# A change to a kernel

A Trainium2 kernel in Tile for eight cores. Each change is traced through the code before it is run; then its result is given, and at the end why.

## The inputs

From the reference program:

~~~python
D_MODEL = 1024
BATCH = 1
SEQ = 1024
DEPTH = 1
MEM_LEN = 256
N_MLSTM_HEADS = 4
MLSTM_HEAD_DIM = 128
MLSTM_WIDTH = N_MLSTM_HEADS * MLSTM_HEAD_DIM
CONV_WIDTH = 4
MLSTM_CHUNK = 128
N_DIFF_HEADS = 4
DIFF_QK_DIM = 64
DIFF_V_DIM = 2 * DIFF_QK_DIM
DIFF_WIDTH = N_DIFF_HEADS * DIFF_V_DIM
Q_BLOCK = 128
N_MEM_HEADS = 4
MEM_HEAD_DIM = 128
MEM_WIDTH = N_MEM_HEADS * MEM_HEAD_DIM
MIX_WIDTH = MLSTM_WIDTH + DIFF_WIDTH + MEM_WIDTH
IN_WIDTHS = (MLSTM_WIDTH, MLSTM_WIDTH, MLSTM_WIDTH,
             2 * N_DIFF_HEADS * DIFF_QK_DIM, 2 * N_DIFF_HEADS * DIFF_QK_DIM, DIFF_WIDTH, DIFF_WIDTH,
             MEM_WIDTH, MEM_WIDTH)
IN_WIDTH = 4608
NORM_EPS = 1e-6
kernel_name = 'hybrid_mlstm_diffattn_memxattn'
_first_inputs = setup_float32
_narrow_inputs = setup_float32
~~~

The reference program's inputs, by name, type and shape, before any split over the cores:

~~~text
x: bfloat16 [1, 1024, 1024]
mem: bfloat16 [1, 256, 1024]
norm_g: bfloat16 [1, 1024]
w_in: bfloat16 [1, 1024, 4608]
conv_w: bfloat16 [1, 4, 512]
conv_b: bfloat16 [1, 512]
wq_m: bfloat16 [1, 4, 128, 128]
wk_m: bfloat16 [1, 4, 128, 128]
wv_m: bfloat16 [1, 4, 128, 128]
w_if: bfloat16 [1, 1536, 8]
b_if: bfloat16 [1, 8]
mnorm_g: bfloat16 [1, 512]
skip_m: bfloat16 [1, 512]
lam_q1: bfloat16 [1, 64]
lam_k1: bfloat16 [1, 64]
lam_q2: bfloat16 [1, 64]
lam_k2: bfloat16 [1, 64]
dnorm_g: bfloat16 [1, 512]
mem_norm_g: bfloat16 [1, 1024]
w_mem_kv: bfloat16 [1, 1024, 1024]
w_out: bfloat16 [1, 1536, 1024]
final_g: bfloat16 [1024]
~~~

## The kernel

This version passes the check below. Parts that the changes do not touch are left out, as marked.

~~~python
from collections import deque
from concourse import mybir, bass
from concourse.libnrt import PhysicalAddress, get_dma_mask_from_physical, logical_to_physical_core_id
from concourse.masks import make_identity
BF = mybir.dt.bfloat16
F32 = mybir.dt.float32
ALU = mybir.AluOpType
ACTF = mybir.ActivationFunctionType
AX = mybir.AxisListType
ENG = mybir.EngineType
GROUPS = [list(range(8))]
NEG = -1.0e30
EPS = 1e-6
HF = (slice(0, 512), slice(512, 1024))
def input_shard_spec():
    return {"x": (None, ("core_a", "core_b", "hbm"), None)}
def bc(ap, shape):
    return ap.to_broadcast(shape)
class Ctx:
    pass
class Banks:
    def __init__(self, nc, ps, wsb, hT):
        self.nc, self.ps, self.wsb, self.hT, self.q = nc, ps, wsb, hT, deque()
    def bank(self, name, shape=(128, 512), dt=F32):
        return self.ps.tile(list(shape), dt, name=name, tag="b", bufs=8)
    def add(self, cost, fn):
        self.q.append((cost, fn))
    def fill(self, t):
        while self.q and t > 0:
            cost, fn = self.q.popleft()
            fn()
            t -= cost
    def projB(self, i, evac, name):
        for hf in range(2):
            box = []
            def step(k, hf=hf, box=box):
                if k == 0:
                    box.append(self.bank("%s%d" % (name, hf)))
                self.nc.tensor.matmul(box[0][:], self.wsb[:, i, k], self.hT[:, k, HF[hf]], start=(k == 0), stop=(k == 7))
            for k in range(8):
                self.add(0.263, lambda k=k, step=step: step(k))
            self.add(0, lambda hf=hf, box=box: evac(hf, box[0]))
    def projA(self, i, evac, name):
        for g in range(2):
            box = []
            def step(c, k, g=g, box=box):
                if not box:
                    box.append(self.bank("%s%d" % (name, g), (128, 4, 128)))
                t0 = (4 * g + c) * 128
                self.nc.tensor.matmul(box[0][:, c], self.hT[:, k, t0:t0 + 128], self.wsb[:, i, k],
                                      start=(k == 0), stop=(k == 7))
            for c in range(4):
                for k in range(8):
                    self.add(0.066, lambda c=c, k=k, step=step: step(c, k))
            self.add(0, lambda g=g, box=box: evac(g, box[0]))
    def silu2(self, i, th, z, name):
        def evac(h, p):
            self.nc.scalar.activation(out=th[:, HF[h]], in_=p[:], func=ACTF.Tanh, scale=0.5)
            self.nc.vector.scalar_tensor_tensor(out=z[:, HF[h]], in0=th[:, HF[h]], scalar=1.0, in1=p[:],
                                                op0=ALU.add, op1=ALU.mult)
        self.projB(i, evac, name)
def kernel(tc, ins, outs):
    nc = tc.nc
    out = outs[0]
    pid = nc.partition_id()
    SYNC_DEP = mybir.DependencyInfo(mybir.DependencyClass.Sync, mybir.DependencyReason.DATA)
# ... lines 67 to 82 stand in the diff
        hcol = head * 128
        wsb = sb([128, 5, 8, 128], BF, "wsb")
        w_in = ins["w_in"][0]
        def load_w(i):
            if i == 3:
                off = hcol + (1 - role) * 512 + 3072
            elif i == 4:
                off = hcol + 4096
            else:
                off = hcol + role * 1536 + 512 * i
            return nc.sync.dma_start(out=wsb[:, i], in_=rows(w_in[:, bass.ds(off, 128)], 8))
        load_w(0)
        wm = sb([128, 3, 128], BF, "wm")
        for j, n in enumerate(("wq_m", "wk_m", "wv_m")):
            nc.sync.dma_start(out=wm[:, j], in_=ins[n][0][bass.ds(head, 1), :, :].rearrange("o d e -> d (o e)"))
        wif = sb([128, 3, 8], BF, "wif")
        nc.sync.dma_start(out=wif[:], in_=ins["w_if"][0].rearrange("(j c) g -> c j g", c=512)[bass.ds(hcol, 128)])
        warm = sb([128, 2], F32, "warm")
        nc.vector.memset(warm[:], 1.0)
        nc.scalar.activation(out=warm[:, 0:1], in_=warm[:, 1:2], func=ACTF.Sqrt)
        ident = sb([128, 128], BF, "ident")
# ... lines 104 to 112 stand in the diff
        nc.gpsimd.affine_select(out=maskT[:], in_=maskT[:], compare_op=ALU.is_ge, fill=NEG, base=0,
                                pattern=[[1, 128]], channel_multiplier=-1)
# ... lines 115 to 162 stand in the diff
                    nc.vector.tensor_tensor(out=mine[:, sl], in0=xT[c][:],
                                            in1=bc(gT_[:, sl].unsqueeze(2), [128, 2, 128]), op=ALU.mult)
# ... lines 165 to 216 stand in the diff
                for k, hf in [(k, hf) for k in range(6) for hf in range(2)] + [(6, 0), (7, 0), (6, 1), (7, 1)]:
                    nc.tensor.matmul(xp[hf][:], wsb[:, 0, k], hT[:, k, HF[hf]], start=(k == 0), stop=(k == 7))
                nc.scalar.copy(p0[:, 4:516], xp[0][:])
                nc.vector.tensor_copy(p0[:, 516:1028], xp[1][:])
        def after_bcast(dma):
            tc.add_manual_dep(dma.ins, trig0.ins.name, SYNC_DEP, reason="queue behind gather")
            return dma
        after_bcast(load_w(1))
        w_out_sb = sb([128, 12, 1024], BF, "w_out_sb")
        fgb = sb([128, 1024], BF, "fgb")
        def load_tail(trig):
            ds = [nc.sync.dma_start(out=w_out_sb[:, 4 * i:4 * i + 4], in_=rows(ins["w_out"][0][i * 512:(i + 1) * 512, :], 4))
                  for i in (2, 0, 1)]
            ds.append(nc.sync.dma_start(out=fgb[:], in_=ins["final_g"][:].unsqueeze(0).to_broadcast([128, 1024])))
            for d in ds:
                tc.add_manual_dep(d.ins, trig.ins.name, SYNC_DEP, reason="queue order")
        yT = sb([128, 8, 128], BF, "yT")
        yall = sb([128, 8, 128], BF, "yall")
        nc.gpsimd.memset(recv[:], 0.0)
# ... lines 236 to 279 stand in the diff
                rank = arm.logical % 8
                phys = lambda r: logical_to_physical_core_id(arm.logical - rank + r, arm.node_id_4, trn_type="TRN2")
                d = phys(0)
                pa = PhysicalAddress.from_phys(d)
                if rank != 0:
                    cc.remote_dma(yy[:, rank], yo[:], remote_sem=cc.sems[0], pid=pa.pnc, routing_id=pa.rid,
                                  dma_engine_mask=get_dma_mask_from_physical(arm.pa.phys, d))
                else:
                    n = sum(bin(get_dma_mask_from_physical(phys(r), d)).count("1") for r in range(1, 8))
                    cc.wait_entry_barrier(synchronizes=[yy[:]])
                    cc.wait_inc(cc.sems[0], n, acquire=[yy[:]])
        with tc.If(pid == 0):
# ... lines 292 to 307 stand in the diff
    g.after_bcast(g.load_w(3))
    g.after_bcast(g.load_w(2))
    ones_bf = sb([128, 128], BF, "ones_bf")
    nc.gpsimd.memset(ones_bf[:], 1.0)
    onesf = sb([128, 128], F32, "onesf")
    nc.gpsimd.memset(onesf[:], 1.0)
    zf = sb([128, 128], F32, "zf")
    nc.gpsimd.memset(zf[:], 0.0)
# ... lines 316 to 329 stand in the diff
    qT = sb([128, 1024], BF, "qT")
    kT = sb([128, 1024], BF, "kT")
    scb = sb([128, 8, 128], BF, "scb")
# ... lines 333 to 336 left out
    qcT = sb([128, 1024], BF, "qcT")
# ... lines 338 to 347 left out
    def q_rows(lhs, rhs, evac, name):
        for h in range(2):
            def go(h=h):
                p = bank("%s%d" % (name, h), (128, 4, 128))
                for c in range(4):
                    mm(p[:, c], lhs(4 * h + c), rhs(4 * h + c), start=True, stop=True)
                evac(h, p)
            add(0.27, go)
    def q_cols(w, src, evac, name):
        for hf in range(2):
            def go(hf=hf):
                p = bank("%s%d" % (name, hf))
                mm(p[:], w, src[:, HF[hf]], start=True, stop=True)
                evac(hf, p)
            add(0.263, go)
    def act_copy(dst, scale=1.0):
        return lambda h, p: nc.scalar.activation(out=dst(h), in_=p[:], func=ACTF.Copy, scale=scale)
    def dve_copy(dst, scale=1.0):
        return lambda h, p: nc.vector.tensor_scalar(dst(h), p[:], scale, None, ALU.mult)
    with tc.manual_schedule(engines={ENG.PE, ENG.Activation, ENG.DVE}):
        B.projA(1, lambda h, p: nc.scalar.activation(out=tho[:, 4 * h:4 * h + 4], in_=p[:], func=ACTF.Tanh, scale=0.5), "om_ps")
        fill(0.7)
        cv = []
        for hf in range(2):
            p = bank("cv%d" % hf)
            cv.append(p)
            mm(p[:], g.prm[:], g.brow[:], start=True, stop=False)
            for j in range(4):
                mm(p[:], g.diagw[:, j], xm[:, 1 + j + hf * 512:1 + j + hf * 512 + 512], start=False, stop=(j == 3))
        for hf in range(2):
# ... lines 378 to 419 stand in the diff
                t0 = (i * 2 + c) * 128
                mm(p[:, c], qcT[:, t0:t0 + 128], kmT[:], start=True, stop=True)
            nc.vector.tensor_reduce(out=mxn[:, i * 2:i * 2 + 2], in_=p[:], axis=AX.X, op=ALU.max, negate=True)
            for c in range(2):
                nc.gpsimd.tensor_scalar(dgm[:, 2 * i + c], ident[:], mxn[:, 2 * i + c:2 * i + c + 1], 1.0, ALU.mult, ALU.mult)
# ... lines 425 to 460 stand in the diff
        nc.vector.tensor_tensor_scan(out=Lm[:], data0=zf[0:8, :], data1=uT_ps[:], initial=0.0, op0=ALU.max, op1=ALU.max)
        cmx = sb([8, 128], F32, "cmx")
        nc.vector.tensor_copy(cmx[:], bc(Lm[:, 127:128], [8, 128]))
        fill(0.8)
        cm_ps = bank("cm_ps", (128, 8))
        mm(cm_ps[:], cmx[:], identf[0:8, 0:8], start=True, stop=True)
        nc.vector.tensor_tensor_scan(out=R_[:, 1:9], data0=zf[:, 0:8], data1=cm_ps[:], initial=0.0, op0=ALU.max, op1=ALU.max)
        fill(0.35)
# ... lines 469 to 477 stand in the diff
        nc.vector.tensor_tensor(out=E[:, 1], in0=R_[:, 0:8], in1=R_[:, 1:9], op=ALU.subtract)
# ... lines 479 to 499 stand in the diff
        def kv(lo, hi):
            for c in range(lo, hi):
                mm(kvp[c // 3][:, c % 3], kn[:, c], vw[:, c], start=True, stop=True)
        def cf(c):
            k = kvp[c // 3][:, c % 3]
            if c == 0:
                nc.vector.tensor_copy(Cf[:, 0], k)
            else:
                nc.vector.scalar_tensor_tensor(out=Cf[:, c], in0=Cf[:, c - 1], scalar=dec[:, c:c + 1], in1=k,
                                               op0=ALU.mult, op1=ALU.add)
            nc.gpsimd.tensor_copy(Cb[:, c], Cf[:, c])
        def w_go(h):
            nc.vector.tensor_tensor(out=W[:, 4 * h:4 * h + 4], in0=scb[:, 4 * h:4 * h + 4], in1=D[:, 4 * h:4 * h + 4], op=ALU.mult)
        def mst_go(a, hf):
            st = bank("mst%d_%d" % (a, hf))
            mm(st[:], kmT[:, a * 128:(a + 1) * 128], qcT[:, HF[hf]], start=True, stop=False)
            mm(st[:], ones_bf[:], dgm[:].rearrange("p c t -> p (c t)")[:, HF[hf]], start=False, stop=True)
            nc.scalar.activation(out=pT[:, a, HF[hf]], in_=st[:], func=ACTF.Exp)
        def av_go(c0):
            cs = range(c0, min(c0 + 3, 8))
            n = len(cs)
            p = bank("oc%d" % c0, (128, 3, 129))
            for c in cs:
                for a in range(2):
                    mm(p[:, c - c0], pT[:, a, c * 128:(c + 1) * 128], vm[:, a], start=(a == 0), stop=(a == 1))
            nc.vector.reciprocal(rdc[:, c0:c0 + n], p[:, 0:n, 128])
            for c in cs:
                nc.scalar.activation(out=ocn[:, c], in_=p[:, c - c0, 0:128], func=ACTF.Copy, scale=rdc[:, c:c + 1])
        def oct_go():
            p = bank("ocT", (128, 8, 128), BF)
            for c in range(8):
# ... lines 531 to 558 stand in the diff
        hj = sb([128, 128], F32, "hj")
        for c0 in (0, 3, 6):
            cs = range(c0, min(c0 + 3, 8))
            n = len(cs)
            np_ = bank("np%d" % c0, (128, 3, 129))
            ip_ = bank("ip%d" % c0, (128, 3, 129))
            for c in cs:
                mm(np_[:, c - c0], W[:, c], va[:, c], start=True, stop=True)
            for c in cs:
                if c:
                    mm(ip_[:, c - c0], qT[:, c * 128:(c + 1) * 128], Cb[:, c - 1], start=True, stop=True)
            nc.scalar.copy(nd[:, c0:c0 + n], np_[:, 0:n])
            fill(1.2)
            for c in cs:
                if c:
                    nc.vector.scalar_tensor_tensor(out=nd[:, c], in0=ip_[:, c - c0], scalar=gT[:, c:c + 1], in1=nd[:, c],
                                                   op0=ALU.mult, op1=ALU.add)
# ... lines 576 to 587 left out
        nc.vector.scalar_tensor_tensor(out=hs[:, 3], in0=hs[:, 1], scalar=1.0 / 128, in1=hs[:, 3], op0=ALU.mult, op1=ALU.add)
        nc.vector.tensor_tensor(out=rd[:, 2], in0=s_, in1=s_, op=ALU.mult)
        nc.vector.scalar_tensor_tensor(out=rd[:, 2], in0=rd[:, 2], scalar=0.25, in1=hs[:, 3], op0=ALU.mult, op1=ALU.mult)
        nc.vector.tensor_scalar(rd[:, 2], rd[:, 2], 0.0, EPS, ALU.max, ALU.add)
        nc.scalar.activation(out=rd[:, 3], in_=rd[:, 2], func=ACTF.Sqrt)
        nc.gpsimd.tensor_scalar(sx[:], xcv[:], mgh[:, 1:2], 1.0, ALU.mult, ALU.mult)
        nc.vector.reciprocal(rd[:, 4], rd[:, 3])
        nc.vector.scalar_tensor_tensor(out=rd[:, 5], in0=rd[:, 4], scalar=0.5, in1=s_, op0=ALU.mult, op1=ALU.mult)
        yn = sb([128, 8, 128], BF, "yn")
        yp = [bank("yp%d" % h, (128, 4, 128), BF) for h in range(2)]
        for c in range(8):
            nc.vector.tensor_scalar(yn[:, c], ht[:, c], hs[:, 2, c:c + 1], rd[:, 5, c:c + 1], ALU.subtract, ALU.mult)
            nc.tensor.transpose(yp[c // 4][:, c % 4], yn[:, c], ident[:])
        t1 = sb([128, 1024], BF, "t1")
        yTf = yT[:].rearrange("p c t -> p (c t)")
        for hf in range(2):
# ... lines 604 to 615 stand in the diff
        nc.sync.dma_start(out=lv[:, j], in_=ins[n][:, :].to_broadcast([128, 64]))
    g.after_bcast(g.load_w(2))
    g.after_bcast(g.load_w(4))
# ... lines 619 to 622 left out
    dg = sb([128, 1], F32, "dg")
    mask = sb([128, 128], BF, "mask")
    nc.gpsimd.memset(mask[:], 0.0)
    nc.gpsimd.affine_select(out=mask[:], in_=mask[:], compare_op=ALU.is_ge, fill=NEG, base=0,
                            pattern=[[-1, 128]], channel_multiplier=1)
    va = sb([128, 8, 129], BF, "vda")
    nc.gpsimd.memset(va[:, :, 128:129], 1.0)
# ... lines 630 to 637 left out
    def S(j):
# ... lines 639 to 675 left out
    def A(j):
# ... lines 677 to 680 left out
        nc.vector.reciprocal(rdn[:, j], o[:, :, 128])
        nc.vector.tensor_scalar(rdn[:, j, 1:2], rdn[:, j, 1:2], nlam, None, ALU.mult)
        nc.scalar.activation(out=od[:, j], in_=o[:, 0, 0:128], func=ACTF.Copy, scale=rdn[:, j, 0:1])
        nc.vector.scalar_tensor_tensor(out=od[:, j], in0=o[:, 1, 0:128], scalar=rdn[:, j, 1:2], in1=od[:, j],
                                       op0=ALU.mult, op1=ALU.add)
        nc.vector.scalar_tensor_tensor(out=dj[:], in0=od[:, j], scalar=1.0, in1=od[:, j],
                                       op0=ALU.mult, op1=ALU.mult, accum_out=oss[:, 0, j:j + 1])
    g_mask = mask[:]
    with tc.manual_schedule(engines={ENG.PE, ENG.Activation, ENG.DVE}):
        for m in range(2):
            nc.vector.tensor_scalar(Q[m][half[m], :], p0[half[m], 4:1028], 0.125, None, ALU.mult)
        def k_ev(h, p):
            nc.vector.tensor_copy(K[0][half[0], HF[h]], p[half[0], :])
            nc.scalar.copy(K[1][half[1], HF[h]], p[half[1], :])
        B.projB(1, k_ev, "k_ps")
        fill(100)
        for j in range(2):
            nc.vector.tensor_tensor(out=lp[:, j], in0=lv[:, 2 * j], in1=lv[:, 2 * j + 1], op=ALU.mult)
# ... lines 699 to 705 stand in the diff
        S(1)
        fill(1.2)
        M(0)
        S(2)
        M(1)
        fill(100)
        B.silu2(4, thc, zc, "zc_ps")
        B.silu2(3, thz, zd, "zd_ps")
        for j in range(8):
            if j + 3 < 8:
                S(j + 3)
# ... lines 717 to 719 left out
            fill(0.8)
            if j:
                A(j - 1)
            fill(0.4)
        fill(100)
# ... lines 725 to 731 stand in the diff
        nc.vector.reciprocal(oss[:, 3], oss[:, 2])
        on = sb([128, 8, 128], BF, "on")
        op = [bank("op%d" % h, (128, 4, 128), BF) for h in range(2)]
        for j in range(8):
            nc.vector.tensor_scalar(on[:, j], od[:, j], oss[:, 3, j:j + 1], None, ALU.mult)
            nc.tensor.transpose(op[j // 4][:, j % 4], on[:, j], ident[:])
        yTf = yT[:].rearrange("p c t -> p (c t)")
# ... lines 739 to 741 stand in the diff
~~~

## The check

Each version is built for the chip and then run in the instruction-level simulator with its race detector on. The run must end, and the outputs must be finite and agree with the reference within bounds. A version can fail by a data race, a semaphore race, a deadlock, NaN or inf, wrong values, a read of memory that it has not written, or a refusal by the build. The simulator fills memory that was never written with NaN and refuses most reads of bytes that still belong to an earlier tile. Tile gives a tile its slot at its first write; tiles of one tag take their slots in the order in which the code first writes them, while other ready work may be reordered; a deadlock over slots is found when the kernel is built. The race detector takes semaphore waits and drains, with what follows from them, as order. Queue order serves between TensorE's matmuls and transposes, except in the row-tile case below; on another engine it does not order a compute instruction's write after an earlier compute instruction's read, whatever the distance. It also counts as data races, when nothing orders them, two engines on one PSUM bank and 32-partition quadrant, reads included; two matmuls from different row tiles of one tiling mode into one bank and quadrant; and two Pool instructions in which different Q7 cores both read or both write the same 16 partitions, the cores being counted from each operand's start partition. A wait on an engine's compute instruction covers its earlier compute instructions. Most reads of SBUF or PSUM bytes last written under another tensor's name are refused, padding included.

## Change 1, to the kernel above

~~~diff
--- before.py
+++ after.py
@@ -67,16 +67,17 @@
     def rows(ap, k):
         return ap.rearrange("(k p) c -> p k c", p=128)
     g = Ctx()
-    with tc.sbuf_pool(name="pool", bufs=1) as pool:
+    with tc.sbuf_pool(name="pool", bufs=1) as pool, tc.psum_pool(name="ps", bufs=1) as ps:
         def sb(shape, dt, name):
             return pool.tile(shape, dt, name=name)
         xs = sb([128, 1024], BF, "xs")
         nc.sync.dma_start(out=xs[:], in_=ins["x"][0])
         mem = sb([128, 2, 1024], BF, "mem")
         nc.sync.dma_start(out=mem[:], in_=ins["mem"][0].rearrange("(a p) d -> p a d", p=128))
-        prg = sb([8, 128], BF, "prg")
-        nc.scalar.dma_start(out=prg[:], in_=ins["norm_g"][0].rearrange("(k p) -> k p", p=128))
-        prm = sb([16, 128], BF, "prm")
+        prg = sb([16, 128], BF, "prg")
+        nc.scalar.dma_start(out=prg[0:8, :], in_=ins["norm_g"][0].rearrange("(k p) -> k p", p=128))
+        nc.scalar.dma_start(out=prg[8:16, :], in_=ins["mem_norm_g"][0].rearrange("(k p) -> k p", p=128))
+        prm = sb([8, 128], BF, "prm")
         nc.vector.memset(prm[:], 0.0)
         role = pid // 4
         head = pid % 4
@@ -104,9 +105,8 @@
         make_identity(nc, ident[:])
         identf = sb([128, 128], F32, "identf")
         nc.gpsimd.tensor_copy(identf[:], ident[:])
-        nc.gpsimd.dma_start(out=prm[0:8, :], in_=ins["mem_norm_g"][0].rearrange("(k p) -> k p", p=128))
-        nc.gpsimd.dma_start(out=prm[8:12, :], in_=ins["conv_w"][0][:, bass.ds(hcol, 128)])
-        for r, n in ((12, "mnorm_g"), (13, "skip_m"), (14, "dnorm_g"), (15, "conv_b")):
+        nc.gpsimd.dma_start(out=prm[0:4, :], in_=ins["conv_w"][0][:, bass.ds(hcol, 128)])
+        for r, n in ((4, "mnorm_g"), (5, "skip_m"), (6, "dnorm_g"), (7, "conv_b")):
             nc.gpsimd.dma_start(out=prm[r:r + 1, :], in_=ins[n][:, bass.ds(hcol, 128)])
         maskT = sb([128, 128], BF, "maskT")
         nc.vector.memset(maskT[:], 0.0)
@@ -115,48 +115,52 @@
         junk = sb([128, 1024], F32, "junk")
         ssa = sb([128, 4], F32, "ssa")
         xn = sb([128, 1024], BF, "xn")
-        gT_ = sb([128, 8], F32, "gT_")
+        gT_ = sb([128, 16], F32, "gT_")
         mine = sb([128, 8, 128], BF, "mine")
         hT = sb([128, 8, 1024], BF, "hT")
         hT4 = hT[:].rearrange("p k (r t) -> p k r t", t=128)
-        prmT = sb([128, 16], F32, "prmT_sb")
+        prmT = sb([128, 8], F32, "prmT_sb")
         mss = sb([128, 6], F32, "mss")
         memT = sb([128, 8, 256], BF, "memT")
         mn = [sb([128, 1024], BF, "mn%d" % a) for a in range(2)]
         wT = sb([128, 3, 128], BF, "wT")
         wg = sb([128, 2, 16], BF, "wg")
         diagw = sb([128, 4, 128], BF, "diagw")
-        brow = sb([16, 512], BF, "brow")
+        brow = sb([8, 512], BF, "brow")
         mgh = sb([128, 2], F32, "mgh")
         p0 = sb([128, 1028], BF, "p0")
         Q = [sb([128, 1024], BF, "Q%d" % m) for m in range(2)]
         K = [sb([128, 1024], BF, "K%d" % m) for m in range(2)]
         nmz = sb([128, 8, 128], BF, "nmz")
-        recv = sb([16, 1024], F32, "recv")
+        recv = sb([128, 8, 16], F32, "recv")
         ycall = sb([128, 8, 128], BF, "ycall")
         half = (slice(0, 64), slice(64, 128))
-        with tc.psum_pool(name="ps0", bufs=1) as ps0, tc.manual_schedule(engines={ENG.PE, ENG.Activation, ENG.DVE}):
-            B = Banks(nc, ps0, wsb, hT)
+        B = Banks(nc, ps, wsb, hT)
+        with tc.manual_schedule(engines={ENG.PE, ENG.Activation, ENG.DVE}):
             nc.scalar.activation(out=junk[:, 0:512], in_=xs[:, 0:512], func=ACTF.Square, accum_out=ssa[:, 0:1])
             nc.vector.scalar_tensor_tensor(out=junk[:, 512:], in0=xs[:, 512:], scalar=1.0, in1=xs[:, 512:],
                                            op0=ALU.mult, op1=ALU.mult, accum_out=ssa[:, 1:2])
             nc.vector.tensor_scalar(ssa[:, 1:2], ssa[:, 1:2], 1.0 / 1024, EPS, ALU.mult, ALU.add)
             nc.scalar.activation(out=ssa[:, 2:3], in_=ssa[:, 0:1], func=ACTF.Sqrt, scale=1.0 / 1024, bias=ssa[:, 1:2])
             nc.vector.reciprocal(ssa[:, 3:4], ssa[:, 2:3])
-            pg_ps = B.bank("pg_ps", (128, 8), BF)
-            nc.tensor.transpose(pg_ps[:], prg[:], ident[0:8, 0:8])
+            pg_ps = B.bank("pg_ps", (128, 16), BF)
+            nc.tensor.transpose(pg_ps[:], prg[:], ident[0:16, 0:16])
             nc.scalar.copy(gT_[:], pg_ps[:])
             wps = B.bank("wps")
+            def warm_pe(n, wps=wps):
+                for _ in range(n):
+                    nc.tensor.matmul(wps[:], ident[:], xs[:, 0:512], start=True, stop=True)
             for hf in range(2):
                 nc.vector.tensor_scalar(xn[:, HF[hf]], xs[:, HF[hf]], ssa[:, 3:4], None, ALU.mult)
-            for _ in range(4):
-                nc.tensor.matmul(wps[:], ident[:], xs[:, 0:512], start=True, stop=True)
+            warm_pe(4)
             xT = []
             for c in range(4):
                 p = B.bank("xT%d" % c, (128, 2, 128), BF)
                 for k in range(2):
                     nc.tensor.transpose(p[:, k], xn[:, (2 * c + k) * 128:(2 * c + k + 1) * 128], ident[:])
                 xT.append(p)
+            for a in range(2):
+                nc.scalar.activation(out=junk[:], in_=mem[:, a], func=ACTF.Square, accum_out=mss[:, a:a + 1])
             with tc.collective(replica_groups=GROUPS, shared_outs=[hT[:]], sems=4) as cc:
                 for c in range(4):
                     sl = slice(2 * c, 2 * c + 2)
@@ -165,52 +169,45 @@
                     inc = cc.remote_dma_broadcast_einops(hT4[:, sl], mine[:, sl], remote_sem=cc.sems[c],
                                                          repeat="R p k f -> S p k R f")
                 trig0 = cc.triggers[0]
-                pt_ps = B.bank("prmT", (128, 16), BF)
-                nc.tensor.transpose(pt_ps[:], prm[:], ident[0:16, 0:16])
-                nc.scalar.copy(prmT[:], pt_ps[:])
-                for a in range(2):
-                    nc.scalar.activation(out=junk[:], in_=mem[:, a], func=ACTF.Square, accum_out=mss[:, a:a + 1])
+                wT_ps = B.bank("wT_ps", (128, 3, 128), BF)
+                for j in range(3):
+                    nc.tensor.transpose(wT_ps[:, j], wm[:, j], ident[:])
                 nc.vector.tensor_scalar(mss[:, 0:2], mss[:, 0:2], 1.0 / 1024, EPS, ALU.mult, ALU.add)
                 nc.scalar.activation(out=mss[:, 2:4], in_=mss[:, 0:2], func=ACTF.Sqrt)
+                nc.scalar.copy(wT[:], wT_ps[:])
                 nc.scalar.activation(out=warm[:, 0:1], in_=warm[:, 1:2], func=ACTF.Tanh)
                 nc.vector.reciprocal(mss[:, 4:6], mss[:, 2:4])
                 for a in range(2):
                     nc.vector.tensor_scalar(mn[a][:], mem[:, a], mss[:, 4 + a:5 + a], None, ALU.mult)
-                for j in range(4):
-                    nc.vector.tensor_scalar(diagw[:, j], ident[:], prmT[:, 8 + j:9 + j], 0.5, ALU.mult, ALU.mult)
-                nc.vector.tensor_scalar(mgh[:], prmT[:, 12:14], 0.5, None, ALU.mult)
-                nc.vector.tensor_scalar(brow[:], bc(identf[0:16, 15:16], [16, 512]), 0.5, None, ALU.mult)
                 nc.vector.memset(wg[:], 0.0)
                 nc.vector.memset(p0[:, 0:4], 0.0)
-                for m in range(2):
-                    o = half[1 - m]
-                    nc.vector.memset(Q[m][o, :], 0.0)
-                wT_ps = B.bank("wT_ps", (128, 3, 128), BF)
-                for j in range(3):
-                    nc.tensor.transpose(wT_ps[:, j], wm[:, j], ident[:])
-                nc.scalar.copy(wT[:], wT_ps[:])
-                for _ in range(4):
-                    nc.tensor.matmul(wps[:], ident[:], xs[:, 0:512], start=True, stop=True)
+                nc.vector.tensor_scalar(brow[:], bc(identf[0:8, 7:8], [8, 512]), 0.5, None, ALU.mult)
                 wg_ps = B.bank("wg_ps", (128, 2, 8))
                 nc.tensor.matmul(wg_ps[:, 0], wT[:, 0], wif[:, 0], start=True, stop=False)
                 nc.tensor.matmul(wg_ps[:, 0], wT[:, 1], wif[:, 1], start=False, stop=True)
                 nc.tensor.matmul(wg_ps[:, 1], wT[:, 2], wif[:, 2], start=True, stop=True)
-                for j in range(2):
-                    nc.scalar.copy(wg[:, j, 0:8].rearrange("p (s a) -> p a s", a=2), wg_ps[:, j].rearrange("p (a s) -> p a s", a=2))
-                for m in range(2):
-                    o = half[1 - m]
-                    nc.gpsimd.memset(K[m][o, :], 0.0)
-                    nc.gpsimd.memset(K[m][o.start:o.start + 1, :], 1.0)
-                nc.gpsimd.memset(nmz[:], 0.0)
-                mps = []
+                warm_pe(2)
                 for a in range(2):
                     mp = B.bank("mp%d" % a, (128, 8, 128), BF)
                     for k in range(8):
                         nc.tensor.transpose(mp[:, k], mn[a][:, k * 128:(k + 1) * 128], ident[:])
                     nc.vector.tensor_tensor(out=memT[:, :, a * 128:(a + 1) * 128], in0=mp[:],
-                                            in1=bc(prmT[:, 0:8].unsqueeze(2), [128, 8, 128]), op=ALU.mult)
-                for _ in range(2):
-                    nc.tensor.matmul(wps[:], ident[:], xs[:, 0:512], start=True, stop=True)
+                                            in1=bc(gT_[:, 8:16].unsqueeze(2), [128, 8, 128]), op=ALU.mult)
+                for j in range(2):
+                    nc.scalar.copy(wg[:, j, 0:8].rearrange("p (s a) -> p a s", a=2), wg_ps[:, j].rearrange("p (a s) -> p a s", a=2))
+                pt_ps = B.bank("prmT", (128, 8), BF)
+                nc.tensor.transpose(pt_ps[:], prm[:], ident[0:8, 0:8])
+                nc.scalar.copy(prmT[:], pt_ps[:])
+                warm_pe(2)
+                for j in range(4):
+                    nc.vector.tensor_scalar(diagw[:, j], ident[:], prmT[:, j:j + 1], 0.5, ALU.mult, ALU.mult)
+                nc.vector.tensor_scalar(mgh[:], prmT[:, 4:6], 0.5, None, ALU.mult)
+                for m in range(2):
+                    o = half[1 - m]
+                    nc.gpsimd.memset(Q[m][o, :], 0.0)
+                    nc.gpsimd.memset(K[m][o, :], 0.0)
+                    nc.gpsimd.memset(K[m][o.start:o.start + 1, :], 1.0)
+                nc.gpsimd.memset(nmz[:], 0.0)
                 for c in range(4):
                     cc.wait_inc(cc.sems[c], inc, acquire=[hT4[:, 2 * c:2 * c + 2]])
                 xp = [B.bank("p0_ps%d" % hf) for hf in range(2)]
@@ -236,44 +233,53 @@
         nc.gpsimd.memset(ycall[:], 0.0)
         for n, v in list(locals().items()):
             setattr(g, n, v)
-        with tc.collective(replica_groups=GROUPS, shared_outs=[recv[:], ycall[:]], sems=2) as cc:
+        nc.gpsimd.memset(yall[:], 0.0)
+        with tc.collective(replica_groups=GROUPS, shared_outs=[recv[:], ycall[:], yall[:]], sems=4) as cc:
             g.cc = cc
+            def send_y(r):
+                cc.remote_dma_broadcast_einops(yall[:], yT[:], remote_sem=cc.sems[r], rearrange="R f S t -> S f R t")
+            def wait_y():
+                cc.wait_inc(cc.sems[1], 16, acquire=[ycall[:]])
+                cc.wait_inc(cc.sems[2], 8, acquire=[yall[:, 4:8]])
+                cc.wait_inc(cc.sems[3], 8, acquire=[yall[:, 0:4]])
+            g.send_y, g.wait_y = send_y, wait_y
             with tc.If(pid < 4) as cmp:
-                with tc.sbuf_pool(name="mpool", bufs=1) as ap, tc.psum_pool(name="mps", bufs=1) as aps:
-                    mlstm_arm(tc, nc, ins, g, ap, aps)
+                with tc.sbuf_pool(name="mpool", bufs=1) as ap:
+                    mlstm_arm(tc, nc, ins, g, ap)
             with cmp.Else():
                 cc.wait_inc(cc.sems[0], 8, acquire=[recv[:]])
-                with tc.sbuf_pool(name="dpool", bufs=1) as ap, tc.psum_pool(name="dps", bufs=1) as aps:
-                    diff_arm(tc, nc, ins, g, ap, aps)
-        with tc.collective(replica_groups=GROUPS, shared_outs=[yall[:]], sems=1) as cc:
-            inc = cc.remote_dma_broadcast_einops(yall[:], yT[:], remote_sem=cc.sems[0], rearrange="R f S t -> S f R t")
-            cc.wait_inc(cc.sems[0], inc, acquire=[yall[:]])
-        with tc.psum_pool(name="ps1", bufs=1) as ps:
-          yc = sb([128, 4, 128], BF, "yc")
-          nc.vector.tensor_tensor(out=yc[:], in0=ycall[:, 0:4], in1=ycall[:, 4:8], op=ALU.mult)
-          po = ps.tile([128, 2, 512], F32, name="po")
-          for hf in range(2):
-              nc.tensor.matmul(po[:, hf], ident[:], xs[:, hf * 512:(hf + 1) * 512], start=True, stop=False)
-          for r in range(4):
-              for hf in range(2):
-                  nc.tensor.matmul(po[:, hf], yc[:, r], w_out_sb[:, 8 + r, hf * 512:(hf + 1) * 512], start=False, stop=False)
-          for hf in range(2):
-              for r in range(8):
-                  nc.tensor.matmul(po[:, hf], yall[:, r], w_out_sb[:, r, hf * 512:(hf + 1) * 512], start=False, stop=(r == 7))
-          ss2 = sb([128, 5], F32, "ss2")
-          for hf in range(2):
-              nc.scalar.activation(out=junk[:, hf * 512:(hf + 1) * 512], in_=po[:, hf], func=ACTF.Square,
-                                   accum_out=ss2[:, hf:hf + 1])
-              if hf == 0:
-                  nc.vector.tensor_scalar(ss2[:, 2:3], ss2[:, 0:1], 1.0 / 1024, EPS, ALU.mult, ALU.add)
-          nc.scalar.activation(out=ss2[:, 3:4], in_=ss2[:, 1:2], func=ACTF.Sqrt, scale=1.0 / 1024, bias=ss2[:, 2:3])
-          nc.vector.reciprocal(ss2[:, 4:5], ss2[:, 3:4])
-          yo = sb([128, 1024], BF, "yo")
-          yo2 = sb([128, 512], BF, "yo2")
-          nc.scalar.activation(out=yo2[:], in_=po[:, 1], func=ACTF.Copy, scale=ss2[:, 4:5])
-          nc.vector.scalar_tensor_tensor(out=yo[:, 0:512], in0=po[:, 0], scalar=ss2[:, 4:5], in1=fgb[:, 0:512],
-                                         op0=ALU.mult, op1=ALU.mult)
-          nc.vector.tensor_tensor(out=yo[:, 512:], in0=yo2[:], in1=fgb[:, 512:], op=ALU.mult)
+                with tc.sbuf_pool(name="dpool", bufs=1) as ap:
+                    diff_arm(tc, nc, ins, g, ap)
+        with tc.manual_schedule(engines={ENG.PE, ENG.Activation, ENG.DVE}):
+            yc = sb([128, 4, 128], BF, "yc")
+            nc.vector.tensor_tensor(out=yc[:], in0=ycall[:, 0:4], in1=ycall[:, 4:8], op=ALU.mult)
+            po = [B.bank("po%d" % hf) for hf in range(2)]
+            wps2 = B.bank("wps2")
+            for hf in range(2):
+                nc.tensor.matmul(po[hf][:], ident[:], xs[:, HF[hf]], start=True, stop=False)
+            warm_pe(4, wps2)
+            for r in range(4):
+                for hf in range(2):
+                    nc.tensor.matmul(po[hf][:], yc[:, r], w_out_sb[:, 8 + r, HF[hf]], start=False, stop=False)
+            for r in range(4, 8):
+                for hf in range(2):
+                    nc.tensor.matmul(po[hf][:], yall[:, r], w_out_sb[:, r, HF[hf]], start=False, stop=False)
+            warm_pe(4, wps2)
+            for hf in range(2):
+                for r in range(4):
+                    nc.tensor.matmul(po[hf][:], yall[:, r], w_out_sb[:, r, HF[hf]], start=False, stop=(r == 3))
+            ss2 = sb([128, 6], F32, "ss2")
+            pf = sb([128, 1024], F32, "pf")
+            nc.scalar.activation(out=junk[:, HF[0]], in_=po[0][:], func=ACTF.Square, accum_out=ss2[:, 0:1])
+            nc.vector.tensor_tensor(out=pf[:, HF[0]], in0=po[0][:], in1=fgb[:, HF[0]], op=ALU.mult)
+            nc.vector.tensor_scalar(ss2[:, 2:3], ss2[:, 0:1], 1.0 / 1024, EPS, ALU.mult, ALU.add)
+            nc.scalar.activation(out=junk[:, HF[1]], in_=po[1][:], func=ACTF.Square, accum_out=ss2[:, 1:2])
+            nc.scalar.activation(out=ss2[:, 3:4], in_=ss2[:, 1:2], func=ACTF.Sqrt, scale=1.0 / 1024, bias=ss2[:, 2:3])
+            nc.vector.tensor_tensor(out=pf[:, HF[1]], in0=po[1][:], in1=fgb[:, HF[1]], op=ALU.mult)
+            nc.vector.reciprocal(ss2[:, 4:5], ss2[:, 3:4])
+            yo = sb([128, 1024], BF, "yo")
+            nc.scalar.activation(out=yo[:, HF[0]], in_=pf[:, HF[0]], func=ACTF.Copy, scale=ss2[:, 4:5])
+            nc.vector.tensor_scalar(yo[:, HF[1]], pf[:, HF[1]], ss2[:, 4:5], None, ALU.mult)
         yy = sb([128, 8, 1024], BF, "yy")
         with tc.collective(replica_groups=GROUPS, shared_outs=[yy[:]], sems=1) as cc:
             for arm in tc.SwitchCoreId([mybir.EngineType.Pool], n=128):
@@ -292,16 +298,16 @@
             nc.scalar.dma_start(out=out[0, 0:128, :], in_=yo[:])
             nc.sync.dma_start(out=out[0, 128:512, :].rearrange("(r p) f -> p r f", p=128), in_=yy[:, 1:4])
             nc.scalar.dma_start(out=out[0, 512:1024, :].rearrange("(r p) f -> p r f", p=128), in_=yy[:, 4:8])
-def mlstm_arm(tc, nc, ins, g, pool, ps):
+def mlstm_arm(tc, nc, ins, g, pool):
     cc = g.cc
     sb = lambda shape, dt, name: pool.tile(shape, dt, name=name)
     ident, identf, maskT, wm, wg, memT, mgh = g.ident, g.identf, g.maskT, g.wm, g.wg, g.memT, g.mgh
     recv, yT, ycall, hT, xm = g.recv, g.yT, g.ycall, g.hT, g.p0
     SC = 128.0 ** -0.5
-    B = Banks(nc, ps, g.wsb, hT)
+    B = g.B
     bank, add, fill, mm = B.bank, B.add, B.fill, nc.tensor.matmul
-    bsel = sb([1, 2], BF, "bsel")
-    nc.sync.dma_start(out=bsel[:], in_=ins["b_if"][:, :].rearrange("o (a h) -> o a h", a=2)[:, :, bass.ds(g.head, 1)])
+    bsel = sb([128, 8], BF, "bsel")
+    nc.sync.dma_start(out=bsel[:], in_=ins["b_if"][:, :].to_broadcast([128, 8]))
     wkv = sb([128, 2, 8, 128], BF, "wkv")
     for j in range(2):
         g.after_bcast(nc.sync.dma_start(out=wkv[:, j], in_=g.rows(ins["w_mem_kv"][0][:, bass.ds(g.hcol + 512 * j, 128)], 8)))
@@ -316,14 +322,18 @@
     tri = sb([128, 128], F32, "tri")
     nc.gpsimd.affine_select(out=tri[:], in_=onesf[:], compare_op=ALU.is_ge, fill=0.0, base=0,
                             pattern=[[1, 128]], channel_multiplier=-1)
-    selc = sb([8, 8, 128], F32, "selc")
-    nc.gpsimd.tensor_copy(selc[:], bc(identf[0:8, 0:8].unsqueeze(2), [8, 8, 128]))
-    bself = sb([1, 8, 2], F32, "bself")
-    nc.gpsimd.tensor_copy(bself[:], bc(bsel[:].unsqueeze(1), [1, 8, 2]))
-    sel = sb([16, 2], F32, "sel")
+    selc = sb([40, 8, 128], BF, "selc")
+    nM2 = sb([40, 128], BF, "nM2")
+    nc.gpsimd.memset(selc[:], 0.0)
+    nc.gpsimd.memset(nM2[:], 0.0)
+    for r0 in (0, 32):
+        nc.gpsimd.tensor_copy(selc[r0:r0 + 8], bc(identf[r0:r0 + 8, r0:r0 + 8].unsqueeze(2), [8, 8, 128]))
+    bsend = sb([128, 8, 2], F32, "bsend")
+    nc.gpsimd.memset(bsend[:], 0.0)
+    nc.gpsimd.tensor_scalar(bsend[:, 0:4], bsel[:].rearrange("p (a s) -> p s a", a=2), 0.25, 1.0, ALU.mult, ALU.mult)
     xcv = sb([128, 1024], BF, "xcv")
     thc = sb([128, 1024], BF, "thc")
-    gsb = sb([16, 1024], F32, "gsb")
+    gsb = sb([128, 8, 16], F32, "gsb")
     kn = sb([128, 8, 128], BF, "kn")
     va = sb([128, 8, 129], BF, "va")
     nc.gpsimd.memset(va[:, :, 128:129], 1.0)
@@ -378,42 +388,27 @@
             nc.scalar.activation(out=thc[:, HF[hf]], in_=cv[hf][:], func=ACTF.Tanh)
             nc.vector.scalar_tensor_tensor(out=xcv[:, HF[hf]], in0=thc[:, HF[hf]], scalar=1.0, in1=cv[hf][:],
                                            op0=ALU.add, op1=ALU.mult)
-        fill(1.3)
-        gp = []
-        for hf in range(2):
-            p = bank("gp%d" % hf, (16, 512))
-            gp.append(p)
-            mm(p[:], wg[:, 1], xm[:, 4 + hf * 512:516 + hf * 512], start=True, stop=False)
-        for hf in range(2):
-            mm(gp[hf][:], wg[:, 0], xcv[:, HF[hf]], start=False, stop=True)
-        nc.scalar.copy(gsb[:, HF[0]], gp[0][:])
-        nc.vector.tensor_copy(gsb[:, HF[1]], gp[1][:])
-        cc.remote_dma_broadcast_einops(recv[:], gsb[:], remote_sem=cc.sems[0], rearrange="R (S a) t -> S (R a) t")
+        gp = bank("gp", (128, 8, 16))
+        for c in range(8):
+            mm(gp[:, c], xm[:, 4 + c * 128:132 + c * 128], wg[:, 1], start=True, stop=False)
+            fill(0.05 if c < 4 else 0.14)
+            mm(gp[:, c], xcv[:, c * 128:(c + 1) * 128], wg[:, 0], start=False, stop=True)
+        nc.vector.tensor_tensor(out=gsb[:].rearrange("p s (c a) -> p c s a", a=2), in0=gp[:].rearrange("p c (s a) -> p c s a", a=2),
+                                in1=bc(bsend[:].unsqueeze(1), [128, 8, 8, 2]), op=ALU.add)
+        cc.remote_dma_broadcast_einops(recv[:], gsb[:], remote_sem=cc.sems[0], rearrange="R p S f -> S p R f")
         g.load_tail(cc.triggers[-1])
-        nc.vector.tensor_reduce(out=sel[:], in_=identf[0:16, 0:16].rearrange("p (r a) -> p a r", a=2), axis=AX.X, op=ALU.add)
         om_rest = list(B.q)
         B.q.clear()
-        q_rows(lambda c: xm[:, 4 + c * 128:132 + c * 128], lambda c: wm[:, 2], dve_copy(lambda h: va[:, 4 * h:4 * h + 4, 0:128]), "v_ps")
-        q_rows(lambda c: xcv[:, c * 128:(c + 1) * 128], lambda c: wm[:, 1], act_copy(lambda h: kn[:, 4 * h:4 * h + 4], SC), "k_ps")
-        q_cols(wm[:, 0], xcv, act_copy(lambda h: qT[:, HF[h]]), "q_ps")
-        q_cols(wm[:, 1], xcv, dve_copy(lambda h: kT[:, HF[h]], SC), "kT_ps")
         def km_go():
             p = bank("km_ps", (128, 256))
             for k in range(8):
                 mm(p[:], wkv[:, 0, k], memT[:, k], start=(k == 0), stop=(k == 7))
             nc.scalar.copy(kmT[:], p[:])
-        add(1.1, km_go)
-        q_rows(lambda c: kT[:, c * 128:(c + 1) * 128], lambda c: qT[:, c * 128:(c + 1) * 128],
-               act_copy(lambda h: scb[:, 4 * h:4 * h + 4]), "sc_ps")
-        B.projB(3, act_copy(lambda h: qcT[:, HF[h]], SC), "qc_ps")
-        B.q.extend(om_rest)
         def vm_go(a):
             p = bank("vm_ps%d" % a, (128, 128))
             for k in range(8):
                 mm(p[:], memT[:, k, a * 128:(a + 1) * 128], wkv[:, 1, k], start=(k == 0), stop=(k == 7))
             nc.scalar.copy(vm[:, a, 0:128], p[:])
-        for a in range(2):
-            add(0.53, lambda a=a: vm_go(a))
         def ms_go(i):
             p = bank("ms_ps%d" % i, (128, 2, 256))
             for c in range(2):
@@ -425,36 +420,45 @@
         def zm_ev(h, p):
             nc.scalar.activation(out=thz[:, HF[h]], in_=p[:], func=ACTF.Tanh, scale=0.5)
             nc.vector.scalar_tensor_tensor(out=zm[:, HF[h]], in0=thz[:, HF[h]], scalar=1.0, in1=p[:], op0=ALU.add, op1=ALU.mult)
-        B.projB(2, zm_ev, "zm_ps")
-        fill(5.6)
+        q_rows(lambda c: xm[:, 4 + c * 128:132 + c * 128], lambda c: wm[:, 2], dve_copy(lambda h: va[:, 4 * h:4 * h + 4, 0:128]), "v_ps")
+        q_rows(lambda c: xcv[:, c * 128:(c + 1) * 128], lambda c: wm[:, 1], act_copy(lambda h: kn[:, 4 * h:4 * h + 4], SC), "k_ps")
+        q_cols(wm[:, 0], xcv, act_copy(lambda h: qT[:, HF[h]]), "q_ps")
+        q_cols(wm[:, 1], xcv, dve_copy(lambda h: kT[:, HF[h]], SC), "kT_ps")
+        add(1.1, km_go)
+        B.projB(3, act_copy(lambda h: qcT[:, HF[h]], SC), "qc_ps")
+        fill(4.6)
         cc.wait_inc(cc.sems[0], 8, acquire=[recv[:]])
-        gsc = bank("gsc")
-        gt = gsc[:, 0:16].rearrange("p (c a) -> p c a", a=2)
-        mm(gsc[:, 0:16], onesf[0:1, :], bself[:].rearrange("p c a -> p (c a)"), start=True, stop=False)
-        for c in range(8):
-            mm(gt[:, c], recv[:, c * 128:(c + 1) * 128], sel[:], start=False, stop=(c == 7))
         gw = sb([128, 10, 8], F32, "gw")
         fa, fe, fl_, lf, P_, F_, u = (gw[:, i] for i in range(7))
-        gts = sb([128, 8, 2], F32, "gts")
+        gts = sb([128, 16], F32, "gts")
         R_ = sb([128, 9], F32, "R_")
         nc.vector.memset(R_[:, 0:1], 0.0)
         nc.vector.memset(P_[:, 0:1], 0.0)
-        nc.vector.tensor_copy(gts[:], gt)
-        f_ap, i_ap = gts[:, :, 1], gts[:, :, 0]
+        nc.vector.tensor_reduce(out=gts[:], in_=recv[:, 0:4].rearrange("p r f -> p f r"), axis=AX.X, op=ALU.add)
+        gt2 = gts[:].rearrange("p (c a) -> p c a", a=2)
+        f_ap, i_ap = gt2[:, :, 1], gt2[:, :, 0]
         nc.vector.scalar_tensor_tensor(out=fa, in0=f_ap, scalar=-1.0, in1=f_ap, op0=ALU.mult, op1=ALU.max)
         nc.scalar.activation(out=fe, in_=fa, func=ACTF.Exp, scale=-1.0)
         nc.scalar.activation(out=fl_, in_=fe, func=ACTF.Ln, bias=1.0)
         nc.scalar.activation(out=warm2[:], in_=fe[:, 0:1], func=ACTF.Exp)
-        fill(2.6)
+        fill(2.0)
+        ms_go(0)
+        ms_go(1)
         nc.vector.scalar_tensor_tensor(out=lf, in0=f_ap, scalar=0.0, in1=fl_, op0=ALU.min, op1=ALU.subtract)
         nc.vector.tensor_tensor_scan(out=P_[:, 1:8], data0=onesf[:, 0:7], data1=lf[:, 0:7], initial=0.0,
                                      op0=ALU.mult, op1=ALU.add)
-        F_ps = gsc[:, 16:24]
+        F_ps = bank("F_ps", (128, 8))[:]
         mm(F_ps, tri[:], lf, start=True, stop=False)
         mm(F_ps, onesf[:], P_, start=False, stop=True)
         nc.vector.tensor_tensor(out=u, in0=i_ap, in1=F_ps, op=ALU.subtract)
         nc.vector.tensor_copy(F_, F_ps)
-        fill(0.3)
+        fill(100)
+        q_rows(lambda c: kT[:, c * 128:(c + 1) * 128], lambda c: qT[:, c * 128:(c + 1) * 128],
+               act_copy(lambda h: scb[:, 4 * h:4 * h + 4]), "sc_ps")
+        B.q.extend(om_rest)
+        for a in range(2):
+            add(0.53, lambda a=a: vm_go(a))
+        B.projB(2, zm_ev, "zm_ps")
         uT_ps = bank("uT_ps", (8, 128))
         nc.tensor.transpose(uT_ps[:], u, identf[:])
         Lm = sb([8, 128], F32, "Lm")
@@ -469,9 +473,14 @@
         rc_ps = bank("rc_ps", (8, 1))
         mm(rc_ps[:], R_[0:1, 0:8], onesf[0:1, 0:1], start=True, stop=True)
         nM = sb([8, 128], F32, "nM")
+        mbs = [bank("mb%d" % h, (128, 4, 128)) for h in range(2)]
+        for h in range(2):
+            mm(mbs[h][:], ident[:], bc(maskT[:].unsqueeze(1), [128, 4, 128]), start=True, stop=False)
         rc_sb = sb([8, 1], F32, "rc_sb")
         nc.vector.tensor_copy(rc_sb[:], rc_ps[:])
         nc.vector.tensor_scalar(nM[:], Lm[:], rc_sb[:], -1.0, ALU.max, ALU.mult)
+        nc.vector.tensor_copy(nM2[0:8, :], nM[:])
+        nc.vector.tensor_tensor(out=nM2[32:40, :], in0=nM[:], in1=nM2[0:8, :], op=ALU.subtract)
         E = sb([128, 4, 8], F32, "E")
         Ee = sb([128, 4, 8], F32, "Ee")
         nc.vector.tensor_tensor(out=E[:, 0], in0=u, in1=R_[:, 1:9], op=ALU.subtract)
@@ -479,21 +488,20 @@
         D = sb([128, 8, 128], BF, "D")
         W = sb([128, 8, 128], BF, "W")
         vw = sb([128, 8, 129], BF, "vw")
-        mbs = [bank("mb%d" % h, (128, 4, 128)) for h in range(2)]
+        nMt_ps = bank("nMt_ps", (128, 8))
+        nc.tensor.transpose(nMt_ps[:], nM[:], identf[0:8, 0:8])
         for c in range(8):
-            mm(mbs[c // 4][:, c % 4], ident[:], maskT[:], start=True, stop=False)
-            if c == 4:
-                nMt_ps = bank("nMt_ps", (128, 8))
-                nc.tensor.transpose(nMt_ps[:], nM[:], identf[0:8, 0:8])
-            mm(mbs[c // 4][:, c % 4], selc[:, c], nM[:], start=False, stop=True)
+            mm(mbs[c // 4][:, c % 4], selc[:, c], nM2[:], start=False, stop=(c % 4 == 3))
         nc.vector.tensor_tensor(out=E[:, 2], in0=nMt_ps[:], in1=R_[:, 0:8], op=ALU.add)
         nc.vector.tensor_tensor(out=E[:, 3], in0=nMt_ps[:], in1=F_, op=ALU.subtract)
         wR, dec, gT, floor = (Ee[:, i] for i in range(4))
         nc.scalar.activation(out=Ee[:], in_=E[:], func=ACTF.Exp)
         for c in range(8):
             nc.scalar.activation(out=D[:, c], in_=mbs[c // 4][:, c % 4], func=ACTF.Exp, bias=u[:, c:c + 1])
-        for c in range(7):
+        for c in range(3):
             nc.vector.tensor_scalar(vw[:, c], va[:, c], wR[:, c:c + 1], None, ALU.mult)
+        for c in range(3, 7):
+            nc.gpsimd.tensor_scalar(vw[:, c], va[:, c], wR[:, c:c + 1], 1.0, ALU.mult, ALU.mult)
         Cf = sb([128, 7, 129], F32, "Cf")
         Cb = sb([128, 7, 129], BF, "Cb")
         kvp = [bank("kvp%d" % i, (128, 3, 129)) for i in range(3)]
@@ -531,28 +539,25 @@
                 nc.tensor.transpose(p[:, c], ocn[:, c], ident[:])
             nc.scalar.activation(out=ycT[:], in_=p[:], func=ACTF.Copy, scale=0.5)
             cc.remote_dma_broadcast_einops(ycall[:], ycT[:], remote_sem=cc.sems[1], rearrange="R f S t -> S f R t")
-        zm_q = list(B.q)
-        B.q.clear()
-        for i in range(4):
+        kv(0, 3)
+        fill(0.5)
+        for c in range(3):
+            cf(c)
+        w_go(0)
+        fill(0.5)
+        kv(3, 7)
+        for c in range(3, 7):
+            cf(c)
+        w_go(1)
+        fill(100)
+        for i in (2, 3):
             add(0.27, lambda i=i: ms_go(i))
-        B.q.extend(zm_q)
         for hf in range(2):
             for a in range(2):
                 add(0.53, lambda a=a, hf=hf: mst_go(a, hf))
         for c0 in (0, 3, 6):
             add(0.4, lambda c0=c0: av_go(c0))
         add(0.6, oct_go)
-        fill(1.0)
-        kv(0, 3)
-        fill(0.5)
-        kv(3, 7)
-        for c in range(3):
-            cf(c)
-        w_go(0)
-        for c in range(3, 7):
-            cf(c)
-        w_go(1)
-        fill(3.0)
         nd = sb([128, 8, 129], F32, "nd")
         ht = sb([128, 8, 128], F32, "ht")
         hs = sb([128, 4, 8], F32, "hs")
@@ -604,12 +609,13 @@
             nc.vector.scalar_tensor_tensor(out=t1[:, HF[hf]], in0=yp[hf][:].rearrange("p c t -> p (c t)"), scalar=mgh[:, 0:1],
                                            in1=sx[:, HF[hf]], op0=ALU.mult, op1=ALU.add)
             nc.vector.tensor_tensor(out=yTf[:, HF[hf]], in0=t1[:, HF[hf]], in1=zm[:, HF[hf]], op=ALU.mult)
-        cc.wait_inc(cc.sems[1], 16, acquire=[ycall[:]])
-def diff_arm(tc, nc, ins, g, pool, ps):
+        g.send_y(3)
+        g.wait_y()
+def diff_arm(tc, nc, ins, g, pool):
     cc = g.cc
     sb = lambda shape, dt, name: pool.tile(shape, dt, name=name)
     ident, maskT, Q, K, half, nmz, p0, yT, ycall = g.ident, g.maskT, g.Q, g.K, g.half, g.nmz, g.p0, g.yT, g.ycall
-    B = Banks(nc, ps, g.wsb, g.hT)
+    B = g.B
     bank, add, fill, mm = B.bank, B.add, B.fill, nc.tensor.matmul
     lv = sb([128, 4, 64], BF, "lv")
     for j, n in enumerate(("lam_q1", "lam_k1", "lam_q2", "lam_k2")):
@@ -699,7 +705,7 @@
         nc.vector.tensor_reduce(out=lm[:, 0:2], in_=lp[:], axis=AX.X, op=ALU.add)
         nc.scalar.activation(out=lm[:, 0:2], in_=lm[:, 0:2], func=ACTF.Exp)
         nc.vector.tensor_scalar(lm[:, 2:3], lm[:, 1:2], lm[:, 0:1], -0.2, ALU.subtract, ALU.add)
-        nc.vector.tensor_scalar(dg[:], g.prmT[:, 14:15], 0.5 * 0.8, None, ALU.mult)
+        nc.vector.tensor_scalar(dg[:], g.prmT[:, 6:7], 0.5 * 0.8, None, ALU.mult)
         B.projA(2, lambda h, p: nc.scalar.copy(va[:, 4 * h:4 * h + 4, 0:128], p[:]), "v_ps")
         fill(0.7)
         S(0)
@@ -725,7 +731,6 @@
         A(7)
         cc.remote_dma_broadcast_einops(ycall[:], zc[:].rearrange("p (c t) -> p c t", t=128), remote_sem=cc.sems[1],
                                        rearrange="R f S t -> S f R t")
-        cc.wait_inc(cc.sems[1], 16, acquire=[ycall[:]])
         nc.scalar.activation(out=warm2[:], in_=lm[:, 0:1], func=ACTF.Sqrt)
         nc.vector.tensor_scalar(oss[:, 1], oss[:, 0], 1.0 / 128, EPS, ALU.mult, ALU.add)
         nc.scalar.activation(out=oss[:, 2], in_=oss[:, 1], func=ACTF.Sqrt)
@@ -739,3 +744,5 @@
         for hf in range(2):
             nc.vector.scalar_tensor_tensor(out=yTf[:, HF[hf]], in0=op[hf][:].rearrange("p c t -> p (c t)"),
                                            scalar=dg[:], in1=zd[:, HF[hf]], op0=ALU.mult, op1=ALU.mult)
+        g.send_y(2)
+        g.wait_y()
~~~

### Trace

1. The diff, hunk by hunk:
- One PSUM pool `ps` for the kernel. `prg` is [16,128] with both norm gains, `prm` [8,128].
- `prm` rows renumbered: conv_w 0-3, mnorm_g 4, skip_m 5, dnorm_g 6, conv_b 7.
- `gT_` [128,16], `prmT` [128,8], `brow` [8,512], `recv` [128,8,16]; `B` shared; `warm_pe`; memory squares moved up.
- Preamble reordered; the Q memsets go to Pool beside the K memsets.
- Second collective gains `yall` and now has four semaphores; the tail uses banks `po`, `wps2` and tile `pf`.
- mLSTM: `bsel`, `bsend`, `selc` [40,8,128], `nM2` [40,128], `gsb` reshaped; gates per token; queue reordered; masks first; some `vw` on Pool.
- Both arms end in `send_y`, `wait_y`; `dg` reads column 6.

2. Parameter rows. `brow` is 0.5 times `identf[0:8, 7:8]`, so only row 7, conv_b, is nonzero. `diagw` takes columns 0..3, `mgh` 4:6, `dg` 6. `memT` takes `gT_[:, 8:16]`, the transposed rows 8-15 of `prg`, which the second scalar DMA fills. All agree.

3. Preamble banks. Does a ninth bank block? First writes run pg_ps, wps, xT0..3, wT_ps, wg_ps: eight. mp0 needs a slot, and pg_ps is freed by `nc.scalar.copy(gT_[:], pg_ps[:])`, which needs only the transpose. mp1, prmT and xp follow freed xT and wT_ps slots, whose readers stand earlier. No cycle.

4. `gp`. For c=0, `start=True` clears the bank's bits and writes 16 columns; the second matmul accumulates there. Only then does c=1 start, and its clear leaves c=0's data. c=7 ends likewise. The `fill` between uses other banks. On bits, as the Trainium skill's PSUM page states, data outlive the clear.

5. Gate exchange. `gsb` is written as (c s a) through `p s (c a)`, three free dims, one PSUM input. `recv[:, 0:4]` summed over four senders adds four times 0.25 of the bias: one bias. `gt2` splits (c a), so `[:, :, 1]` is the forget gate. `bsend[:, 4:8]` is zeroed by its memset. Correct.

6. Semaphores. `sems[0]` keeps 8 increments from four senders, `sems[1]` 16 from eight. mLSTM cores send `yT` on `sems[3]`, diff cores on `sems[2]`, with waits of 8 on `yall[:, 0:4]` and `yall[:, 4:8]`, at the same two per sender. Each arm sends before `g.wait_y()`. No cross-core cycle, and no semaphore has two meanings.

7. Queue costs. Before `ms_go(0)`: v 0.54, k 0.54, q 0.526, kT 0.526, km 1.1 make 3.232, then qc in 0.263 steps. `fill(4.6)` runs six qc steps; `fill(2.0)` runs eight more, so half 0 and its evacuation are done. `ms_go(0)` and `ms_go(1)` read `qcT` columns 0..511 only. Good. `fill(100)` completes half 1. `sc_ps` (0.54) runs in `fill(0.8)`, before `w_go(0)`.

8. With `B.q` shared, do leftovers reach `diff_arm`? After `w_go(1)` a `fill(100)` empties the queue. The adds are 0.27 twice, 0.53 four times, 0.4 three times, 0.6. The first `fill(1.2)` runs four entries, the second three, the third the last three. Nothing leaks, whatever the left-out lines do.

9. `mbs`. `mm(mbs[h][:], ident[:], bc(maskT...), start=True)` sets all 512 columns' bits; each of c=0..3 and 4..7 adds at `c % 4` with `start=False`. `nMt_ps` has its own bank. Contraction over 40 rows: rows 8-31 of `selc` and `nM2` are memset to zero. `nM2[32:40]` holds the bf16 remainder; DVE reads both inputs at partition 0. About 16 bits of `nM` survive, enough. Live banks there: mb0, mb1, nMt_ps, then kvp0..2 and one or two of the fills; under eight.

10. New Pool instructions. In order:
`memset(selc[:])`, `memset(nM2[:])`, `tensor_copy(selc[0:8], ...)`, `tensor_copy(selc[32:40], ...)`, `memset(bsend[:])`, `tensor_scalar(bsend[:, 0:4], ...)`.
The check counts cores from each operand's start partition, and counts shared partitions, not shared bytes.
- `memset(nM2[:])` starts at 0 with 40 partitions: core 2 writes 32-39.
- `tensor_copy(selc[32:40])` starts at 32: core 0 writes 32-39.
- `memset(bsend[:])` starts at 0 with 128 partitions: core 2 writes 32-47.
Different cores write the same 16-partition group. Is anything ordering them?

11. Waits. The first copy needs the `selc` memset, and a wait on that covers the earlier Pool work (`onesf`, `zf`, `tri`). The copy at r0=32 needs the same memset and `identf`, both already observed. The `nM2` memset comes after the `selc` memset, so that wait does not cover it, and no operand of the copy touches `nM2`. `selc[0:8]` and `selc[32:40]` are disjoint, which adds nothing. On the other side, `memset(bsend[:])` has no producer to await and touches none of the copy's bytes, so core 2 may write 32-47 while core 0 still writes `selc[32:40]`. The Trainium skill's GPSIMD page states that consecutive Pool instructions are no barrier between the Q7 cores. Dependencies here are found by accessed bytes, which these pairs do not share. The suspicion stands: two unordered pairs.

12. Do the relocated Pool memsets have the same fault? `Q[0][64:128]`, `K[0][64:128]`, `K[0][64:65]` all start at 64, so the same cores serve the same partitions. `Q[1][0:64]` and `K[1][0:64]` start at 0 on disjoint partitions. `K[1][0:1]` rewrites bytes of `K[1][0:64]`; a wait there covers all earlier memsets, so `nmz` comes after the ones at 64. `K[1][0:1]` against `nmz` is core 0 in both. What stands between `maskT`'s `affine_select` and the first memset at 64 includes the collective, whose instructions are not printed; no verdict rests on it. The contrast is useful: here an overlapping rewrite gives the wait, and step 11 has none after its copy.

13. Remaining places. `vw` for c=3..6 on Pool reads SBUF only and starts at 0. In the tail, ACT and DVE both read `po[0]`; they share one tile, so they are serialized. `yc`, `po` and `pf` are written before they are read. Space: `recv` and `gsb` shrink by 3.5 KiB each and `selc` by 2 KiB, while `pf` adds 4 KiB.

14. Weighing. Arithmetic, queue, banks and semaphores close. The one open place is `tensor_copy(selc[32:40], ...)`, which moves partitions 32-39 from core 2 to core 0 between the `nM2` and `bsend` memsets, with no wait on either side. The forecast is a data race reported between Pool instructions in the mLSTM arm; the doubt is whether the builder adds a same-engine wait that the printed code does not show.

Verdict before the run: it fails with a data race (chance of passing: 27 in 100).

### Result

The version passed the check.

## Why change 1 passed

A near version deadlocked:

~~~text
concourse.bass_interp.DeadlockException: Deadlock detected!
Tile om_ps0_358 (needed by I-304, BassTileConditionalBlock from kernel.py::246) is waiting for a slot of tag 'b' of pool 'ps' (bufs=8); only 1 of that tag's slots is held (by wps_178), but this control-flow block can't start until as many are free as its body uses.
If the tiles on a line above must be live at the same time, raise bufs= for their tag or give some of them another tag.
Core 0, ins I-1485, InstTensorTensor from kernel.py::255 deadlocked waiting for instruction I-865, InstRemoteWaitInc from kernel.py::242 to complete in instruction I-1485
[cut]
~~~

From that version to this one:

~~~diff
--- before.py
+++ after.py
@@ -148,5 +148,5 @@
             nc.scalar.copy(gT_[:], pg_ps[:])
             wps = B.bank("wps")
-            def warm_pe(n):
+            def warm_pe(n, wps=wps):
                 for _ in range(n):
                     nc.tensor.matmul(wps[:], ident[:], xs[:, 0:512], start=True, stop=True)
@@ -255,7 +255,8 @@
             nc.vector.tensor_tensor(out=yc[:], in0=ycall[:, 0:4], in1=ycall[:, 4:8], op=ALU.mult)
             po = [B.bank("po%d" % hf) for hf in range(2)]
+            wps2 = B.bank("wps2")
             for hf in range(2):
                 nc.tensor.matmul(po[hf][:], ident[:], xs[:, HF[hf]], start=True, stop=False)
-            warm_pe(4)
+            warm_pe(4, wps2)
             for r in range(4):
                 for hf in range(2):
@@ -264,5 +265,5 @@
                 for hf in range(2):
                     nc.tensor.matmul(po[hf][:], yall[:, r], w_out_sb[:, r, HF[hf]], start=False, stop=False)
-            warm_pe(4)
+            warm_pe(4, wps2)
             for hf in range(2):
                 for r in range(4):
@@ -474,6 +475,6 @@
         nM = sb([8, 128], F32, "nM")
         mbs = [bank("mb%d" % h, (128, 4, 128)) for h in range(2)]
-        for c in range(8):
-            mm(mbs[c // 4][:, c % 4], ident[:], maskT[:], start=True, stop=False)
+        for h in range(2):
+            mm(mbs[h][:], ident[:], bc(maskT[:].unsqueeze(1), [128, 4, 128]), start=True, stop=False)
         rc_sb = sb([8, 1], F32, "rc_sb")
         nc.vector.tensor_copy(rc_sb[:], rc_ps[:])
@@ -491,5 +492,5 @@
         nc.tensor.transpose(nMt_ps[:], nM[:], identf[0:8, 0:8])
         for c in range(8):
-            mm(mbs[c // 4][:, c % 4], selc[:, c], nM2[:], start=False, stop=True)
+            mm(mbs[c // 4][:, c % 4], selc[:, c], nM2[:], start=False, stop=(c % 4 == 3))
         nc.vector.tensor_tensor(out=E[:, 2], in0=nMt_ps[:], in1=R_[:, 0:8], op=ALU.add)
         nc.vector.tensor_tensor(out=E[:, 3], in0=nMt_ps[:], in1=F_, op=ALU.subtract)
~~~

The place most easily broken is the one tag "b" with `bufs=8`, now shared by the preamble, both arms and the tail through one `B` (`g.B` in the arms). The rule comes from the message: a control-flow block "can't start until as many are free as its body uses". With eight slots and "only 1 of that tag's slots is held (by wps_178)", the refusal means that the body uses all eight.

In the near version the tail's two `warm_pe(4)` calls wrote `wps`, a preamble tile. Its last accessor stood after the `tc.If`, so its slot stayed held across the block while the block waited for eight; the tail waited in turn for the arms.

This version gives the tail its own bank, `wps2 = B.bank("wps2")`, and passes it in `warm_pe(4, wps2)`; `def warm_pe(n, wps=wps)` keeps the old tile for preamble calls. The last use of `wps` is then the second `warm_pe(2)`, before the `If`. `wps2` and `po` take slots only at their first writes, in the tail.

The `mbs` lines of the diff have no part in the deadlock: they use the same two banks. They mend a second fault that the deadlock hid. In the near version each bank took four mask matmuls with `start=True`, and each cleared the written-bits of the whole bank. Only the last of the four column blocks kept its bits, so on a chip the later `start=False` matmuls would have overwritten the mask in the other three instead of adding to it.

The original kernel closed `ps0` after the preamble and gave each arm and the tail a pool of their own.

The near version's build deadlock gave no program, so nothing of it could reach a chip. This version's pass is the simulator's; a chip was not run.

The trace in hindsight. Step 11 went wrong in its conclusion, "two unordered pairs", which step 14 repeats as "with no wait on either side". It took "Dependencies here are found by accessed bytes, which these pairs do not share" as the builder's only source of waits, and the printed order as the issue order; neither was checked. The need for a wait between Q7 cores is sound, but the absence of one was never shown: Tile generates the waits between Pool instructions, so the source prints none either way. The race detector reported neither the `nM2` nor the `bsend` pair. Likely a generated wait or the chosen schedule orders them; the run does not show which, and a chip was not run.

Step 3 counted the preamble's slots but stopped there, and no step asked which bank lives across `tc.If`. Listing every use of `wps` against `wps2` would have shown that `wps` is not used after the block, and why the default argument exists. The counts in steps 7 and 8 hold on recount. Step 9's "under eight" does not: its own list of six banks and one or two of the fills makes seven or eight, which eight slots still hold.

To carry over. When pools are merged so that one PSUM tag serves code before, inside and after a conditional block, find each tile's last use: one used on both sides of the block holds its slot throughout, unless its later use can be reordered ahead of the block. A missing wait cannot be inferred from Tile source, which does not print the waits that Tile generates.
